# A change to a kernel

A Trainium2 kernel in raw Bass. Each change is traced through the code before it is run; then its result is given, and at the end why.

## The inputs

From the reference program:

~~~python
D_MODEL = 1024
BATCH = 1
SEQ = 512
DEPTH = 1
HGRN_EXPAND = 128
HGRN_WIDTH = D_MODEL
HGRN_HEADS = HGRN_WIDTH // HGRN_EXPAND
HGRN_HEAD_V = HGRN_WIDTH // HGRN_HEADS
HGRN_CHUNK = 16
POOL_WINDOWS = (2, 4, 8, 16)
POOL_GROUPS = len(POOL_WINDOWS)
POOL_WIDTH = D_MODEL
POOL_GROUP_DIM = POOL_WIDTH // POOL_GROUPS
D_FF = 4 * D_MODEL
IN_COLS = 4 * HGRN_WIDTH + POOL_WIDTH + 2 * D_MODEL
DEEPNORM_ALPHA = (2.0 * DEPTH) ** 0.25
DEEPNORM_BETA = (8.0 * DEPTH) ** -0.25
LN_EPS = 1e-5
RMS_EPS = 1e-6
DEPTH_2 = 2
HEAD_DIM = 64
FOX_HEADS = 8
RET_HEADS = 8
FOX_WIDTH = FOX_HEADS * HEAD_DIM
RET_WIDTH = RET_HEADS * HEAD_DIM
EVEN_MIX_WIDTH = FOX_WIDTH + RET_WIDTH
FOX_Q_BLOCK = 128
RET_CHUNK = 128
EVEN_SIZES = (FOX_WIDTH, FOX_WIDTH, FOX_WIDTH, FOX_HEADS, RET_WIDTH, RET_WIDTH, RET_WIDTH, EVEN_MIX_WIDTH)
EVEN_IN = sum(EVEN_SIZES)
EVEN_SPLITS = tuple(int(v) for v in np.cumsum(EVEN_SIZES)[:-1])
NSA_HEADS = 16
NSA_KV_GROUPS = 4
N_BRANCH = 3
CMP_BLOCK = 32
def setup_inputs(seed=0):
    out = dict(first_inputs(seed))
    for name, value in second_inputs(seed + 1).items():
        if name != "x":
            out[name + "_2"] = value
    return out
def setup_inputs(seed=0):
    import zlib
    import numpy as np
    out = dict(_drawn_inputs(seed))
    spreads = {}
    factors = {'lb_logits': 5.079,
     'hgrn_norm_g': 6.294,
     'pool_scale': 3.667,
     'even_b_f_2': 41.875,
     'even_gn_g_2': 2.906,
     'odd_norm_g_2': 3.447,
     'odd_b_gate_2': 7.003,
     'odd_pe_k_2': 8.0,
     'odd_pe_v_2': 3.591}
    for name, (base, spread) in spreads.items():
        noise = np.random.default_rng([zlib.crc32(name.encode()), seed]).standard_normal(out[name].shape)
        drawn = base * np.exp(spread * noise) if base else spread * noise
        out[name] = __import__('jax').numpy.asarray(drawn.astype(out[name].dtype))
    for name, factor in factors.items():
        out[name] = (out[name] * factor).astype(out[name].dtype)
    return out
~~~

## The kernel

This version passes the check below. Parts that the changes do not touch are left out, as marked.

~~~python
from contextlib import ExitStack
import numpy as np
import concourse.bass as bass
from concourse import mybir
F32 = mybir.dt.float32
U32 = mybir.dt.uint32
F16 = mybir.dt.float16
ALU = mybir.AluOpType
ACT = mybir.ActivationFunctionType
AX_X = mybir.AxisListType.X
RMAX = bass.bass_isa.ReduceOp.max
P = 128
SEQ = 512
DM = 1024
TT = SEQ // P
KC = DM // P
SLOTW = 256
NSLOT = 3
NHIGH = 2
# ... lines 20 to 25 left out
HD = 64
NH = 16
NG = 4
NC = 31
LN_EPS = 1e-5
RMS_EPS = 1e-6
GN_EPS = 1e-5
ALPHA = 2.0 ** 0.25
# ... lines 34 to 50 left out
    tok = (np.arange(TT)[None, :] * P + p[:, None])[:, :, None]
# ... lines 52 to 60 left out
    c["eps"] = np.tile(np.array([LN_EPS, RMS_EPS, GN_EPS, 1.0], np.float32), (P, 1))
    lg = np.log(1.0 - 2.0 ** (-5.0 - np.arange(8)))
    pos = np.arange(SEQ)
    up = np.exp(lg[:, None] * pos[None, :])
    dn = np.exp(-lg[:, None] * pos[None, :]) * HD ** -0.5
# ... lines 66 to 75 left out
def build(nc, a, out):
# ... lines 77 to 79 left out
    with ctx:
        def sb(name, shape, dt=F32):
# ... lines 82 to 84 left out
        wring = sb("wring", [P, NSLOT, KC, SLOTW])
        whigh = sb("whigh", [P, NHIGH, KC, SLOTW], F16)
        xT = sb("xT", [P, KC, SEQ])
        slab = [sb(f"slab{i}", [P, 8, SEQ]) for i in range(6)]
        side = sb("side", [P, 18, SEQ])
        res = side[:, 0:8, :].rearrange("p (t h) n -> p t (h n)", t=TT)
        scr = sb("scr", [P, 6, SEQ])
        ident = sb("ident", [P, P])
# ... lines 93 to 107 left out
        eps = sb("eps", [P, 4])
        stat = sb("stat", [P, TT, 20])
# ... lines 110 to 116 left out
        hbias = sb("hbias", [P, 4])
        ps = [ctx.enter_context(nc.psum_tensor(f"bank{i}", [P, SEQ], F32)) for i in range(8)]
# ... lines 119 to 130 stand in the diff
        stream.append(("wp", a["w_pool"][0].rearrange("g (k p) d -> p (g k) d", p=P), SLOTW, 8))
        add("f", W, 1024, 1024)
# ... lines 133 to 166 left out
        SPLIT = {"pool", "gb", "f", "q", "v", "og", "ga", "wa", "up0", "up1", "up2", "up3", "qf", "kf", "vf", "fl", "qr",
                 "kr", "vr", "ze", "kc", "vc", "ks", "kw", "vs", "vw", "gl", "qo", "zo"}
        split_slots = [i for i, (key, *_) in enumerate(stream) if key in SPLIT]
        NSPLIT = len(split_slots)
        wexp = sb("wexp", [P, NSPLIT])
        wsc = sb("wsc", [P, NSPLIT])
        winv = sb("winv", [P, NSPLIT])
        INPUTS = ("tr0", "gated", "ln1", "rms_e", "rms_o")
        xexp = sb("xexp", [P, 8])
        xsc = sb("xsc", [P, 8])
# ... lines 177 to 186 left out
        def slot_at(key, slot):
            return [i for i, (k, *_) in enumerate(stream) if k == key][slot]
        def split_index(key, slot=0):
# ... lines 190 to 202 left out
        w_in = [sem(f"w_in{j}") for j in range(NSLOT)]
        x_in = [sem(f"x_in{t}") for t in range(TT)]
        act_chain = sem("act_chain")
        dve_chain = sem("dve_chain")
        S = {}
        mm_done, act_read, dve_read = sem("mm_done"), sem("act_read"), sem("dve_read")
# ... lines 209 to 225 stand in the diff
                counted[stage + kind] = (s, n)
                n += results
        def s_(name):
            if name in counted:
                return counted[name][0]
            if name not in S:
                S[name] = sem(name)
            return S[name]
        def n_(name, n):
            return n + (counted[name][1] if name in counted else 0)
        def counter():
            counts = {}
            def own(s):
                counts[s] = counts.get(s, 0) + 1
                return counts[s]
# ... lines 241 to 260 left out
        gain = {
            "ln1": (scr[:, 2:4, :], a["ln1_g"]), "ln1_b": (scr[:, 4:6, :], a["ln1_b"]),
            "ln2": (scr[:, 2:4, :], a["ln2_g"]), "ln2_b": (scr[:, 4:6, :], a["ln2_b"]),
            "rms_e": (slab[1][:, 0:2, :], a["even_norm_g_2"]), "rms_o": (slab[0][:, 0:2, :], a["odd_norm_g_2"]),
            "rms_f": (bytok(slab[4])[:, 2:4, 512:DM], a["final_g_2"].rearrange("(o n) -> o n", o=1)),
        }
        pooledT, mixT, kT, qT, vslab, gateT = slab
        xhalves = halves(xT[:, :, :])
# ... lines 269 to 271 left out
        normed = bytok(slab[5])
# ... lines 273 to 288 left out
        w2 = [side[:, 10, 128 * i:128 * i + 128].rearrange("p (k n) -> p k n", k=2) for i in (0, 1)]
# ... lines 290 to 310 left out
        FOX, NSA = Att("fox", 8, 1), Att("nsa", NH, 2)
        SCR_S = 4
        TPB = ps[3:6]
# ... lines 314 to 377 left out
        def _(pe):
            at = [0]
            def slot(key):
                i = at[0]
                assert stream[i][0] == key, (stream[i][0], key)
                at[0] += 1
                if key in SPLIT:
                    n = split_slots.index(i)
                    pe.wait_ge(s_("w_low"), n + 1)
                    return whigh[:, n % NHIGH, :, :], low_of(i)
                pe.wait_ge(w_in[i % NSLOT], 16 * (i // NSLOT + 1))
                return wring[:, i % NSLOT, :, :]
            def feat_tile(name, w, wcol, src, bank, width=P):
                (wh, wl), (xh, xl) = w, src
                for k in range(KC):
                    pe.matmul(bank, wh[:, k, wcol:wcol + width], xh[:, k, :], start=k == 0, stop=False)
# ... lines 394 to 406 stand in the diff
                    for t in range(TT):
# ... lines 408 to 437 stand in the diff
                Q = [qT[:, h, :]] + [side[:, 9 * b + 5 + i, :] for i in range(4)]
                for i in range(6):
                    r = 6 * h + i
                    if r >= 4:
                        h0, i0 = divmod(r - 4, 6)
# ... lines 443 to 446 left out
                    bank = SA[r % 4]
                    pe.wait_ge(s_("hg_lv"), 6 * h + min(i + 1, 5) + (i >= 4))
                    if i < 4:
                        kk, qq = (kT[:, h, :], Q[0]) if i == 0 else (K[i - 1], Q[i - 1])
                        for j in range(TT):
                            mm = pe.matmul(bank[:, j * P:(j + 1) * P], kk[:, j * P:(j + 1) * P],
                                           qq[:, j * P:(j + 1) * P], start=True, stop=True)
                    elif i == 4:
                        pe.matmul(bank[:, 0:P], K[3][:, 0:P], Q[3][:, P:2 * P], start=True, stop=True)
                        pe.matmul(bank[:, P:3 * P], K[4][:, 0:P], Q[4][:, 2 * P:4 * P], start=True, stop=True)
                        mm = pe.matmul(bank[:, 3 * P:4 * P], K[3][:, 2 * P:3 * P], Q[3][:, 3 * P:4 * P],
# ... lines 458 to 579 left out
            def compressed_attention():
                for g in range(NG + 1):
                    if g < NG:
                        if g >= 2:
                            pe.wait_ge(s_("cs_ev"), 4 * (g - 1))
                        for hg in range(4):
                            h = 4 * g + hg
                            r = h % 2 * HD
                            for t in range(TT):
                                c = (hg // 2 * TT + t) * NC
                                mm = pe.matmul(SA[2 * (g % 2) + hg % 2][:, c:c + NC], NSA.q(h, t), kcmp[r:r + HD, g * NC:(g + 1) * NC],
                                               start=True, stop=True)
                        mm.then_inc(s_("cs_mm"), 1)
                    if g >= 1:
                        pe.wait_ge(s_("cs_p"), g)
                        for hg in range(4):
# ... lines 596 to 598 left out
                            for t in range(TT):
                                c = (hg * TT + t) * NC
# ... lines 601 to 607 stand in the diff
            feat("gb", 8, xhalves, SB)
            pe.wait_ge(s_("pool_ev"), n_("pool_ev", 8))
            w = slot("wp")
            for m in range(8):
# ... lines 612 to 614 left out
                for k in range(2):
                    mm = pe.matmul(SA[m % 4][:, :], w[:, m // 2 * 2 + k, m % 2 * P:(m % 2 + 1) * P],
# ... lines 617 to 647 left out
            pe.wait_ge(s_("gated"), 8)
# ... lines 649 to 671 stand in the diff
            w = slot("fl")
            pe.wait_ge(s_("kf_ev"), n_("kf_ev", 4))
            feat_tile("fl", w, 0, xhalves, SA[0][0:8, :], width=8)
            pe.wait_ge(s_("vf_ev"), n_("vf_ev", 8))
            feat("qr", 4, xhalves, SB)
# ... lines 677 to 687 left out
            pe.wait_ge(s_("fox_y"), 4)
# ... lines 689 to 699 stand in the diff
            feat("ks", 2, xhalves, SA)
            feat("kw", 2, xhalves, SB)
            pe.wait_ge(s_("ks_ev"), n_("ks_ev", 2))
            tok("vs", 1, xhalves, SA)
# ... lines 704 to 716 left out
            pe.wait_ge(s_("kw_ev"), n_("kw_ev", 2))
# ... lines 718 to 724 stand in the diff
            own = counter()
            def ev(name, n, dst, func=ACT.Copy, bank=None, **kw):
# ... lines 727 to 737 stand in the diff
                                   scale=xsc[:, c:c + 1]).then_inc(s_("x_high"), 1)
            def high(i):
                if i < len(stream) and stream[i][0] in SPLIT:
                    n, m = split_slots.index(i), stream[i][2]
                    if n >= NHIGH:
                        key, _, _, results = stream[split_slots[n - NHIGH]]
                        act.wait_ge(s_(key + "_mm"), n_(key + "_mm", results))
                    act.wait_ge(s_("w_scale"), n + 1)
                    act.activation(whigh[:, n % NHIGH, :, 0:m], wring[:, i % NSLOT, :, 0:m], ACT.Copy,
                                   scale=wsc[:, n:n + 1]).then_inc(s_("w_high"), 1)
            def period(key, slot=0):
                high(slot_at(key, slot) + 1)
            def rstd(name, kind, t):
                act.wait_ge(s_(name + "_v"), n_(name + "_v", t + 1))
                v = stat[:, t, 16:17]
                e, sc = (0, 1.0) if kind == "ln" else (1, 1.0 / DM)
                act.activation(v, v, ACT.Ln, bias=eps[:, e:e + 1], scale=sc).then_inc(act_chain, 1)
# ... lines 755 to 768 stand in the diff
                if m % 2 == 0:
                    period("pool", m // 2)
                if m >= 2:
                    act.wait_ge(s_("pooled"), m - 1)
                ev("pool", m, vpad[m % 2][:, CH:], bank=SA[m % 4][:, :], scale=undo("pool", m // 2))
# ... lines 774 to 844 left out
            for h in range(HEADS_H + 2):
# ... lines 846 to 849 left out
                if h < HEADS_H:
                    ev("og", h, gateT[:, h, :], ACT.Sigmoid, bank=SB[2][:, :], scale=undo("og", h // 2))
                    high(first_og + h + 1)
                if h >= 2:
                    act.wait_ge(s_("gate_x"), h - 1)
                    act.activation(ghalves[0][:, h - 2, :], qT[:, h - 2, :], ACT.Copy, scale=xsc[:, 1:2]).then_inc(s_("gate_high"), 1)
                if 1 <= h <= HEADS_H:
# ... lines 857 to 867 stand in the diff
                        period(f"up{b}", m // 2)
# ... lines 869 to 882 stand in the diff
                ev("qf", m, slab[0][:, m, :], bank=SB[m][:, :], scale=undo_q("qf", m // 2))
            for m in range(4):
                if m % 2 == 0:
                    period("kf", m // 2)
# ... lines 887 to 894 left out
            ins = act.activation(frow[0], SA[0][0:8, :], ACT.Identity, bias=bf_[:, 0:1], scale=undo("fl", 0)[0:8, :])
# ... lines 896 to 966 left out
            for h in range(8):
                for j in range(TT):
# ... lines 969 to 971 left out
                    act.activation(pT(h)[:, j, j * P:], SA[j][:, j * P:], ACT.Copy).then_inc(s_("rt_ea"), 1)
# ... lines 973 to 975 left out
                if h % 2 == 1 and h >= 3:
# ... lines 977 to 988 stand in the diff
                    act.wait_ge(s_(name + "_mm"), n_(name + "_mm", m + 1))
                    bank = (SA, SB)[x][m]
                    for o in range(2):
                        r = slice(o * HD, o * HD + HD)
                        act.activation(a2[x][0:HD, 2 * m + o, :], bank[r, :], ACT.Copy, scale=undo(name, 0)[r, :])
                        ins = act.activation(a2[x][HD:P, 2 * m + o, 0:SEQ - 1], bank[r, 1:SEQ], ACT.Copy, scale=undo(name, 0)[r, :])
                    ins.then_inc(s_(name + "_ev"), 1)
                    act.wait_ge(s_(name + "_ev"), own(s_(name + "_ev")))
            for x in range(2):
# ... lines 998 to 1001 left out
                for m in range(2):
                    c = 2 * x + m
                    banks = (SA, SB)[x]
                    act.activation(hbias[:, c:c + 1], banks[2 + m][:, 0:1], ACT.Copy).then_inc(act_chain, 1)
                    act.wait_ge(act_chain, own(act_chain))
                    act.activation(hsig[:, 128 * c:128 * c + NG * NC], banks[m][:, 0:NG * NC], ACT.Sigmoid,
                                   bias=hbias[:, c:c + 1]).then_inc(s_("hid_sg"), 1)
# ... lines 1009 to 1047 left out
            for g in range(NG + 1):
                if g < NG:
                    act.wait_ge(s_("cs_d"), g + 1)
                    act.activation(csc[g % 2], csc[g % 2], ACT.Exp, scale=-1.0).then_inc(s_("cs_e"), 1)
                    act.wait_ge(s_("cs_e"), own(s_("cs_e")))
                if g >= 1:
                    for hg in range(4):
                        n = 4 * (g - 1) + hg
                        act.wait_ge(s_("ct_mm"), n + 1)
# ... lines 1057 to 1065 stand in the diff
            def scale_of(e, sc, inv, factor):
                dve.tensor_scalar(e, e, LEAST, None, ALU.max).then_inc(dve_chain, 1)
# ... lines 1068 to 1074 left out
                dve.reciprocal(sc, e).then_inc(dve_chain, 1)
# ... lines 1076 to 1096 left out
            def measure(i):
                if i < len(stream) and stream[i][0] in SPLIT:
                    key, _, m, _ = stream[i]
                    n = split_slots.index(i)
                    c = slice(n, n + 1)
                    dve.wait_ge(w_in[i % NSLOT], 16 * (i // NSLOT + 1))
                    dve.tensor_reduce(wsc[:, c], wring[:, i % NSLOT, :, 0:m], mybir.AxisListType.XY, ALU.max,
                                      apply_absolute_value=True).then_inc(s_("w_max"), 1)
                    dve.wait_ge(s_("w_all"), n + 1)
                    x = input_of(i)
                    last = scale_of(wexp[:, c], wsc[:, c], winv[:, c], xinv[:, x:x + 1])
                    if key in QSLOTS:
                        q = QSLOTS[key] + i - first_slot(key)
                        last = dve.tensor_scalar(invq[:, q:q + 1], winv[:, c], float(P) ** -0.5 if key == "q" else -HD ** -0.5,
                                                 None, ALU.mult)
                    last.then_inc(s_("w_scale"), 1)
                    dve.wait_ge(s_("w_scale"), own(s_("w_scale")))
            def low(i):
                if i < len(stream) and stream[i][0] in SPLIT:
                    n, m = split_slots.index(i), stream[i][2]
                    dve.wait_ge(s_("w_high"), n + 1)
                    dve.scalar_tensor_tensor(low_of(i)[:, :, 0:m], wring[:, i % NSLOT, :, 0:m], wsc[:, n:n + 1],
                                             whigh[:, n % NHIGH, :, 0:m], ALU.mult, ALU.subtract).then_inc(s_("w_low"), 1)
            def before(key, slot=0):
# ... lines 1121 to 1130 stand in the diff
                                             xhalves[0][:, 4 * h:4 * h + 4, t * P:(t + 1) * P], ALU.mult,
# ... lines 1132 to 1181 stand in the diff
                dve.wait_ge(x_in[t], 16)
                dve.tensor_reduce(xmax[:, t:t + 1], res[:, t, :], AX_X, ALU.max, apply_absolute_value=True).then_inc(dve_chain, 1)
                dve.wait_ge(dve_chain, own(dve_chain))
# ... lines 1185 to 1191 stand in the diff
            dve.wait_ge(consts_in, NCONST)
            dve.tensor_reduce(xmax[:, 1:2], ng[:, :], AX_X, ALU.max, apply_absolute_value=True).then_inc(s_("x_max"), 1)
# ... lines 1194 to 1269 left out
            def hgrn_levels(h):
                b = h % 2
                K = [side[:, 9 * b + i, :] for i in range(5)]
                Q = [qT[:, h, :]] + [side[:, 9 * b + 5 + i, :] for i in range(4)]
# ... lines 1274 to 1359 left out
            for m in range(8):
# ... lines 1361 to 1364 left out
                dve.scalar_tensor_tensor(kT[:, m, :], SB[m % 4][:, :], undo("wa", m // 2), kT[:, m, :], ALU.mult, ALU.mult).then_inc(dve_chain, 1)
                dve.wait_ge(dve_chain, own(dve_chain))
                dve.tensor_tensor(mixT[:, m, :], mixT[:, m, :], kT[:, m, :], ALU.add).then_inc(s_("wa_ev"), 1)
                dve.wait_ge(s_("wa_ev"), own(s_("wa_ev")))
                if m % 2 == 1:
# ... lines 1370 to 1377 stand in the diff
                        before(f"up{b}", m // 2)
                    dve.wait_ge(s_(f"up{b}_ev"), n_(f"up{b}_ev", m + 1))
                    if m == 0 and b >= 2:
                        dve.wait_ge(s_(f"dn{b - 2}_mm"), n_(f"dn{b - 2}_mm", 16))
# ... lines 1382 to 1384 left out
                    if m % 2 == 1:
                        after(f"up{b}", m // 2)
                if b == 3:
# ... lines 1388 to 1398 stand in the diff
                        before(name, m // 2)
                    dve.wait_ge(s_(name + "_mm"), n_(name + "_mm", m + 1))
                    dve.scalar_tensor_tensor(slab[1][:, o + m, :], banks[m][:, :], undo(name, m // 2), slab[3][:, o + m, :],
                                             ALU.mult, ALU.mult).then_inc(s_(name + "_ev"), 1)
# ... lines 1403 to 1473 left out
                dve.tensor_tensor(A.y(m), ob[:, :], slab[5][:, m, :], ALU.mult).then_inc(s_(n + "_y"), 1)
# ... lines 1475 to 1495 left out
            dve.tensor_tensor(scr[:, 1, :], scr[:, 0, :], SB[2][:, :], ALU.subtract).then_inc(s_("rt_cen"), 1)
# ... lines 1497 to 1499 left out
            dve.wait_ge(dve_chain, own(dve_chain))
            dve.tensor_tensor(slab[2][:, 4 + ret_out, :], scr[:, 4, :], slab[5][:, 4 + ret_out, :], ALU.mult)\
# ... lines 1502 to 1509 stand in the diff
                    after(key, i)
            for x in range(2):
# ... lines 1512 to 1524 left out
                dve.scalar_tensor_tensor(gates[:, t, :], SA[t][:, 0:48], undo("gl", 0), bgate[:, :], ALU.mult, ALU.add).then_inc(s_("gl_ev"), 1)
# ... lines 1526 to 1532 left out
            for g in range(NG):
# ... lines 1534 to 1553 left out
                dve.reciprocal(rc, sm).then_inc(dve_chain, 1)
# ... lines 1555 to 1559 left out
                dve.wait_ge(dve_chain, own(dve_chain))
                x4 = csc[b].rearrange("p (h n) -> p h n", h=4)
# ... lines 1562 to 1569 stand in the diff
    "even_norm_g_2": None, "even_w_in_2": None, "even_b_f_2": None, "even_gn_g_2": None, "even_w_out_2": None,
    "odd_norm_g_2": None, "odd_w_in_2": None, "odd_b_gate_2": None, "odd_pe_k_2": None, "odd_pe_v_2": None,
# ... lines 1572 to 1588 left out
~~~

## The check

Each version is built for the chip and then run in the instruction-level simulator with its race detector on. The run must end, and the outputs must be finite and agree with the reference within bounds. A version can fail by a data race, a semaphore race, a deadlock, NaN or inf, wrong values, a read of memory that it has not written, or a refusal by the build. The simulator fills memory that was never written with NaN and refuses most reads of bytes that still belong to an earlier tile.

## Change 1, to the kernel above

~~~diff
--- before.py
+++ after.py
@@ -119,12 +119,14 @@
         SA, SB = ps[0:4], ps[4:8]
         block = ctx.enter_context(nc.Block())
         stream = []
+        PAIRED = {"o1", "dn3", "oe", "oo"}
         def cols(w, c0, n=SLOTW):
             return w[:, c0:c0 + n].rearrange("(k p) n -> p k n", p=P)
         def add(key, w, c0, n, tiles=2):
             for i, c in enumerate(range(0, n, SLOTW)):
                 m = min(SLOTW, n - c)
-                stream.append((key, cols(w, c0 + c, m), m, tiles * (i + 1)))
+                last = 15 if key in PAIRED and i == 2 else tiles * (i + 1)
+                stream.append((key, cols(w, c0 + c, m), m, last))
         W = a["w_in"][0]
         add("pool", W, 4096, 1024)
         add("gb", W, 6144, 1024)
@@ -209,17 +211,17 @@
         mlp = [(f"{x}{b}", n) for b in range(4) for x, n in (("up", 8), ("dn", 16))]
         counted = {}
         for s, kind, stages in (
-            (mm_done, "_mm", [("tr0", 8), ("pool", 8), ("gb", 8), ("wp", 8), ("f", 8), ("q", 8), ("v", 16), ("wa", 8), ("o1", 16), ("ln1", 8), *mlp, ("rms_e", 8), ("qf", 4), ("kf", 4),
-                              ("vf", 8), ("fl", 1), ("qr", 4), ("kr", 4), ("vr", 8), ("ze", 8), ("oe", 16), ("rms_o", 8),
+            (mm_done, "_mm", [("tr0", 8), ("pool", 8), ("gb", 8), ("wp", 8), ("f", 8), ("q", 8), ("v", 16), ("wa", 8), ("o1", 16), *mlp, ("qf", 4), ("kf", 4),
+                              ("vf", 8), ("fl", 1), ("qr", 4), ("kr", 4), ("vr", 8), ("ze", 8), ("oe", 16),
                               ("kc", 2), ("vc", 2), ("ck", 2), ("cv", 2), ("cmp", 2), ("ks", 2), ("kw", 2), ("vs", 4),
                               ("vw", 4), ("gl", 4), ("qo", 8), ("zo", 8), ("oo", 16)]),
             (act_read, "_ev", [("pool", 8), ("gb", 8), ("f", 8), ("v", 16),
                                *[x for x in mlp if x[0][0] == "u"], ("qf", 4), ("kf", 4), ("vf", 8), ("fl", 1),
                                ("vr", 8), ("kc", 2), ("vc", 2), ("cmp", 2), ("ks", 2), ("kw", 2), ("vs", 4),
                                ("vw", 4), ("qo", 8)]),
-            (dve_read, "_ev", [("tr0", 8), ("wp", 8), ("q", 8), ("wa", 8), ("o1", 16), ("ln1", 8),
-                               *[x for x in mlp if x[0][0] == "d"], ("rms_e", 8), ("qr", 4),
-                               ("kr", 4), ("ze", 8), ("oe", 16), ("rms_o", 8), ("gl", 4), ("zo", 8), ("oo", 16)]),
+            (dve_read, "_ev", [("tr0", 8), ("wp", 8), ("q", 8), ("wa", 8), ("o1", 16),
+                               *[x for x in mlp if x[0][0] == "d"], ("qr", 4),
+                               ("kr", 4), ("ze", 8), ("oe", 16), ("gl", 4), ("zo", 8), ("oo", 16)]),
         ):
             n = 0
             for stage, results in stages:
@@ -394,13 +396,25 @@
                     pe.matmul(bank, wh[:, k, wcol:wcol + width], xl[:, k, :], start=False, stop=False)
                     mm = pe.matmul(bank, wl[:, k, wcol:wcol + width], xh[:, k, :], start=False, stop=k == KC - 1)
                 mm.then_inc(s_(name + "_mm"), 1)
-            def feat(name, nm, src, banks):
-                for n in range(nm):
+            def feat(name, nm, src, banks, first=0):
+                for n in range(first, nm):
                     if n >= 4:
                         pe.wait_ge(s_(name + "_ev"), n_(name + "_ev", n - 3))
                     if n % 2 == 0:
                         w = slot(name)
                     feat_tile(name, w, n % 2 * P, src, banks[n % 4][:, :])
+            def tok_tile(name, w, t, src, bank):
+                tt = slice(t * P, (t + 1) * P)
+                for k in range(KC):
+                    if name in SPLIT:
+                        (wh, wl), (xh, xl) = w, src
+                        width = bank.shape[-1]
+                        pe.matmul(bank, xh[:, k, tt], wh[:, k, 0:width], start=k == 0, stop=False)
+                        pe.matmul(bank, xh[:, k, tt], wl[:, k, 0:width], start=False, stop=False)
+                        mm = pe.matmul(bank, xl[:, k, tt], wh[:, k, 0:width], start=False, stop=k == KC - 1)
+                    else:
+                        mm = pe.matmul(bank, src[:, k, tt], w[:, k, :], start=k == 0, stop=k == KC - 1)
+                mm.then_inc(s_(name + "_mm"), 1)
             def tok(name, nslots, src, banks, width=SLOTW):
                 for s in range(nslots):
                     w = slot(name)
@@ -408,30 +422,49 @@
                         n = s * TT + t
                         if n >= 4:
                             pe.wait_ge(s_(name + "_ev"), n_(name + "_ev", n - 3))
-                        bank, tt = banks[n % 4][:, 0:width], slice(t * P, (t + 1) * P)
+                        tok_tile(name, w, t, src, banks[n % 4][:, 0:width])
+            def turn_tile(name, src, banks, t):
+                for h in range(2):
+                    n = 2 * t + h
+                    if n >= 4:
+                        pe.wait_ge(s_(name + "_ev"), n_(name + "_ev", n - 3))
+                    for j in range(4):
+                        mm = pe.transpose(banks[n % 4][:, j * P:(j + 1) * P],
+                                          src[:, t, (4 * h + j) * P:(4 * h + j + 1) * P], ident[:, :])
+                    mm.then_inc(s_(name + "_mm"), 1)
+            def tok_and_norm(name, src, banks, norm, nsrc, nbanks, lag, key, fbanks):
+                tok(name, 2, src, banks)
+                w2, w3 = slot(name), slot(name)
+                for t in range(TT):
+                    for s, w in enumerate((w2, w3)):
+                        n = 8 + 2 * t + s
+                        pe.wait_ge(s_(name + "_ev"), n_(name + "_ev", n - 3))
+                        tok_tile(name, w, t, src, banks[n % 4][:, 0:SLOTW])
+                    if norm and t >= lag:
+                        pe.wait_ge(s_(norm + "_y"), t - lag + 1)
+                        turn_tile(norm, nsrc, nbanks, t - lag)
+                if not norm:
+                    return
+                for t in range(TT - lag, TT - 1):
+                    pe.wait_ge(s_(norm + "_y"), t + 1)
+                    turn_tile(norm, nsrc, nbanks, t)
+                pe.wait_ge(s_(name + "_ev"), n_(name + "_ev", 16))
+                pe.wait_ge(s_(norm + "_ev"), n_(norm + "_ev", 6))
+                wh, wl = slot(key)
+                xh, xl = xhalves
+                for part in (slice(0, 3 * P), slice(3 * P, SEQ)):
+                    if part.start > 0:
+                        pe.wait_ge(s_(norm + "_y"), TT)
+                        turn_tile(norm, nsrc, nbanks, TT - 1)
+                        pe.wait_ge(s_(norm + "_ev"), n_(norm + "_ev", 8))
+                    for m in range(2):
                         for k in range(KC):
-                            if name in SPLIT:
-                                (wh, wl), (xh, xl) = w, src
-                                pe.matmul(bank, xh[:, k, tt], wh[:, k, 0:width], start=k == 0, stop=False)
-                                pe.matmul(bank, xh[:, k, tt], wl[:, k, 0:width], start=False, stop=False)
-                                mm = pe.matmul(bank, xl[:, k, tt], wh[:, k, 0:width], start=False, stop=k == KC - 1)
-                            else:
-                                mm = pe.matmul(bank, src[:, k, tt], w[:, k, 0:width], start=k == 0, stop=k == KC - 1)
-                        mm.then_inc(s_(name + "_mm"), 1)
-            def turn(name, src, banks):
-                for t in range(TT):
-                    if name == "tr0":
-                        pe.wait_ge(x_in[t], 16)
-                    else:
-                        pe.wait_ge(s_(name + "_y"), n_(name + "_y", t + 1))
-                    for h in range(2):
-                        n = 2 * t + h
-                        if n >= 4:
-                            pe.wait_ge(s_(name + "_ev"), n_(name + "_ev", n - 3))
-                        for j in range(4):
-                            mm = pe.transpose(banks[n % 4][:, j * P:(j + 1) * P],
-                                              src[:, t, (4 * h + j) * P:(4 * h + j + 1) * P], ident[:, :])
-                        mm.then_inc(s_(name + "_mm"), 1)
+                            bank, ww = fbanks[m][:, part], slice(m * P, (m + 1) * P)
+                            pe.matmul(bank, wh[:, k, ww], xh[:, k, part], start=k == 0, stop=False)
+                            pe.matmul(bank, wh[:, k, ww], xl[:, k, part], start=False, stop=False)
+                            mm = pe.matmul(bank, wl[:, k, ww], xh[:, k, part], start=False, stop=k == KC - 1)
+                        if part.start > 0:
+                            mm.then_inc(s_(key + "_mm"), 1)
             def hgrn_scores(h):
                 b = h % 2
                 K = [side[:, 9 * b + i, :] for i in range(5)]
@@ -601,7 +634,9 @@
                                 mm = pe.transpose(SB[n % 4][0:NC, t * P:(t + 1) * P], csc[(g - 1) % 2][:, c:c + NC], ident[:, :])
                             mm.then_inc(s_("ct_mm"), 1)
             pe.wait_ge(ident_in, 16)
-            turn("tr0", res, SB)
+            for t in range(TT):
+                pe.wait_ge(x_in[t], 16)
+                turn_tile("tr0", res, SB, t)
             pe.wait_ge(s_("tr0_ev"), n_("tr0_ev", 8))
             feat("pool", 8, xhalves, SA)
             pe.wait_ge(consts_in, NCONST)
@@ -649,23 +684,17 @@
             feat("wa", 8, ghalves, SB)
             pe.wait_ge(s_("ga_ev"), n_("ga_ev", 8))
             pe.wait_ge(s_("wa_ev"), n_("wa_ev", 8))
-            tok("o1", 4, mixT, SA)
-            turn("ln1", res, SB)
+            tok_and_norm("o1", mixT, SA, "ln1", res, SB, 1, "up0", SA)
             for b in range(4):
-                if b == 0:
-                    pe.wait_ge(s_("ln1_ev"), n_("ln1_ev", 8))
-                    pe.wait_ge(s_("o1_ev"), n_("o1_ev", 16))
-                else:
+                if b > 0:
                     pe.wait_ge(s_(f"up{b - 1}_ev"), n_(f"up{b - 1}_ev", 8))
                     pe.wait_ge(s_(f"dn{b - 1}_ev"), n_(f"dn{b - 1}_ev", 16))
-                feat(f"up{b}", 8, xhalves, SA)
+                feat(f"up{b}", 8, xhalves, SA, first=0 if b else 2)
                 pe.wait_ge(s_(f"hid{b}"), 8)
-                tok(f"dn{b}", 4, slab[2 * (b % 2)], SB)
-            pe.wait_ge(s_("up3_ev"), 8)
-            turn("rms_e", normed, SA)
-            pe.wait_ge(s_("rms_e_ev"), n_("rms_e_ev", 8))
-            pe.wait_ge(s_("dn3_ev"), 16)
-            feat("qf", 4, xhalves, SB)
+                if b < 3:
+                    tok(f"dn{b}", 4, slab[2 * (b % 2)], SB)
+            tok_and_norm("dn3", slab[2], SB, "rms_e", normed, SA, 2, "qf", SB)
+            feat("qf", 4, xhalves, SB, first=2)
             feat("kf", 4, xhalves, SA)
             pe.wait_ge(s_("qf_ev"), n_("qf_ev", 4))
             tok("vf", 2, xhalves, SB)
@@ -689,11 +718,7 @@
             pe.wait_ge(s_("fox_te"), len(FOX.steps))
             retention()
             pe.wait_ge(s_("yr"), 4)
-            tok("oe", 4, slab[2], SA)
-            turn("rms_o", normed, SB)
-            pe.wait_ge(s_("rms_o_ev"), n_("rms_o_ev", 8))
-            pe.wait_ge(s_("oe_ev"), n_("oe_ev", 16))
-            feat("kc", 2, xhalves, SA)
+            tok_and_norm("oe", slab[2], SA, "rms_o", normed, SB, 1, "kc", SA)
             feat("vc", 2, xhalves, SB)
             compress()
             pe.wait_ge(s_("cmp_ev"), n_("cmp_ev", 2))
@@ -718,7 +743,7 @@
             attention(NSA)
             pe.wait_ge(s_("nsa_y"), 8)
             pe.wait_ge(s_("nsa_te"), len(NSA.steps))
-            tok("oo", 4, slab[1], SA)
+            tok_and_norm("oo", slab[1], SA, None, None, None, 0, None, None)
             assert at[0] == len(stream)
         @block.scalar
         def _(act):
@@ -727,11 +752,56 @@
                 act.wait_ge(s_(name + "_mm"), n_(name + "_mm", n + 1))
                 act.activation(dst, bank, func, **kw).then_inc(s_(name + "_ev"), 1)
                 act.wait_ge(s_(name + "_ev"), own(s_(name + "_ev")))
-            def turned(name, banks):
+            def turned(name, banks, t):
                 c = INPUTS.index(name)
                 act.wait_ge(s_("x_scale"), c + 1)
-                for n in range(8):
-                    t, h = divmod(n, 2)
+                for h in range(2):
+                    n = 2 * t + h
+                    act.wait_ge(s_(name + "_mm"), n_(name + "_mm", n + 1))
+                    act.activation(xhalves[0][:, 4 * h:4 * h + 4, t * P:(t + 1) * P],
+                                   banks[n % 4][:, :].rearrange("p (j n) -> p j n", j=4), ACT.Copy,
+                                   scale=xsc[:, c:c + 1]).then_inc(s_("x_high"), 1)
+            def high(i):
+                if i < len(stream) and stream[i][0] in SPLIT:
+                    n, m = split_slots.index(i), stream[i][2]
+                    if n >= NHIGH:
+                        key, _, _, results = stream[split_slots[n - NHIGH]]
+                        act.wait_ge(s_(key + "_mm"), n_(key + "_mm", results))
+                    act.wait_ge(s_("w_scale"), n + 1)
+                    act.activation(whigh[:, n % NHIGH, :, 0:m], wring[:, i % NSLOT, :, 0:m], ACT.Copy,
+                                   scale=wsc[:, n:n + 1]).then_inc(s_("w_high"), 1)
+            def period(key, slot=0):
+                high(slot_at(key, slot) + 1)
+            def root(name, kind, t):
+                act.wait_ge(s_(name + "_v"), t + 1)
+                c = 16 if kind == "ln" else 17
+                e, sc = (0, 1.0) if kind == "ln" else (1, 1.0 / DM)
+                act.activation(stat[:, t, c:c + 1], stat[:, t, c:c + 1], ACT.Sqrt, bias=eps[:, e:e + 1],
+                               scale=sc).then_inc(s_(name + "_r"), 1)
+            def squares(name, t, x):
+                act.wait_ge(s_(x), t + 1)
+                act.activation(scr[:, 0:2, :].rearrange("p a n -> p (a n)"), res[:, t, :], ACT.Square,
+                               accum_out=stat[:, t, 17:18]).then_inc(s_(name + "_v"), 1)
+            def norms(ln, rms, banks, key, x=None):
+                lag = 2 if ln and rms else 1
+                for t in range(TT):
+                    if ln:
+                        root(ln, "ln", t)
+                    if rms:
+                        squares(rms, t, x or ln + "_y")
+                        root(rms, "rms", t)
+                    if banks and t >= lag:
+                        turned(rms or ln, banks, t - lag)
+                    if key and t == 2:
+                        high(slot_at(key, 0))
+                if banks:
+                    for t in range(TT - lag, TT):
+                        turned(rms or ln, banks, t)
+            def turned(name, banks, t):
+                c = INPUTS.index(name)
+                act.wait_ge(s_("x_scale"), c + 1)
+                for h in range(2):
+                    n = 2 * t + h
                     act.wait_ge(s_(name + "_mm"), n_(name + "_mm", n + 1))
                     act.activation(xhalves[0][:, 4 * h:4 * h + 4, t * P:(t + 1) * P],
                                    banks[n % 4][:, :].rearrange("p (j n) -> p j n", j=4), ACT.Copy,
@@ -755,14 +825,10 @@
                 act.wait_ge(act_chain, own(act_chain))
                 act.activation(v, v, ACT.Exp, scale=-0.5).then_inc(s_(name + "_r"), 1)
                 act.wait_ge(s_(name + "_r"), own(s_(name + "_r")))
-            def squares(name, t):
-                act.wait_ge(s_(name + "_x"), n_(name + "_x", t + 1))
-                act.activation(scr[:, 0:2, :].rearrange("p a n -> p (a n)"), res[:, t, :], ACT.Square,
-                               accum_out=stat[:, t, 16:17]).then_inc(s_(name + "_v"), 1)
-                act.wait_ge(s_(name + "_v"), own(s_(name + "_v")))
             for dst, src in const_loads:
                 act.dma_start(dst, src, allow_slow_non_contiguous=True).then_inc(consts_in, 16)
-            turned("tr0", SB)
+            for t in range(TT):
+                turned("tr0", SB, t)
             high(0)
             act.wait_ge(s_("pads"), 1)
             for m in range(8):
@@ -857,11 +923,7 @@
                     hgrn_square(h - 1)
             for i in range(4):
                 period("wa", i)
-            for i in range(4):
-                period("o1", i)
-            for t in range(TT):
-                rstd("ln1", "ln", t)
-            turned("ln1", SB)
+            norms("ln1", None, SB, "up0")
             for b in range(4):
                 for m in range(8):
                     if m % 2 == 0:
@@ -869,14 +931,10 @@
                     if m >= 2 or b > 0:
                         act.wait_ge(s_(f"hid{b}" if m >= 2 else f"hid{b - 1}"), n_(f"hid{b}" if m >= 2 else f"hid{b - 1}", m - 1 if m >= 2 else 7 + m))
                     ev(f"up{b}", m, scr[:, m % 2, :], ACT.Relu, bank=SA[m % 4][:, :], scale=undo(f"up{b}", m // 2))
-                for i in range(4):
-                    period(f"dn{b}", i)
-            for t in range(TT):
-                rstd("ln2", "ln", t)
-            for t in range(TT):
-                squares("rms_e", t)
-                rstd("rms_e", "rms", t)
-            turned("rms_e", SA)
+                if b < 3:
+                    for i in range(4):
+                        period(f"dn{b}", i)
+            norms("ln2", "rms_e", SA, "qf")
             for m in range(4):
                 if m % 2 == 0:
                     period("qf", m // 2)
@@ -977,12 +1035,7 @@
                     pair_stats((h - 3) // 2)
             pair(3)
             pair_stats(3)
-            for i in range(4):
-                period("oe", i)
-            for t in range(TT):
-                squares("rms_o", t)
-                rstd("rms_o", "rms", t)
-            turned("rms_o", SB)
+            norms(None, "rms_o", SB, "kc", x="oe_x")
             for x, name in enumerate(("kc", "vc")):
                 period(name)
                 for m in range(2):
@@ -1057,9 +1110,7 @@
                         act.activation(pcmp(n), SB[n % 4][0:NC, :], ACT.Copy).then_inc(s_("ct_ev"), 1)
                         act.wait_ge(s_("ct_ev"), own(s_("ct_ev")))
             attention(NSA)
-            for t in range(TT):
-                squares("rms_f", t)
-                rstd("rms_f", "rms", t)
+            norms(None, "rms_f", None, None, x="oo_x")
         @block.vector
         def _(dve):
             own = counter()
@@ -1121,10 +1172,10 @@
                 low(slot_at(key, slot) + 1)
             def after(key, slot=0):
                 measure(slot_at(key, slot) + 2)
-            def turned_low(name, banks, ns):
+            def turned_low(name, banks, t):
                 i = INPUTS.index(name)
-                for n in ns:
-                    t, h = divmod(n, 2)
+                for h in range(2):
+                    n = 2 * t + h
                     dve.wait_ge(s_("x_high"), 8 * (i - (i > 0)) + n + 1)
                     dve.scalar_tensor_tensor(xhalves[1][:, 4 * h:4 * h + 4, t * P:(t + 1) * P],
                                              banks[n % 4][:, :].rearrange("p (j n) -> p j n", j=4), xsc[:, i:i + 1],
@@ -1132,50 +1183,68 @@
                                              ALU.subtract).then_inc(s_(name + "_ev"), 1)
             def folded(x):
                 return x.rearrange("p (a n) -> p a n", a=2)
-            def norm(name, kind, dst, banks=None):
-                dve.wait_ge(s_(name + "_gain"), 16)
-                g = gain[name][0]
-                if kind == "ln":
-                    dve.wait_ge(s_(name + "_b_gain"), 16)
+            def layer_norm(name, t):
+                x = folded(res[:, t, :])
+                for i in range(2):
+                    ins = dve.bn_stats(stat[:, t, 6 * i:6 * i + 6], res[:, t, i * 512:(i + 1) * 512])
+                ins.then_inc(dve_chain, 1)
+                dve.wait_ge(dve_chain, own(dve_chain))
+                dve.bn_aggr(stat[:, t, 15:17], stat[:, t, 0:12]).then_inc(s_(name + "_v"), 1)
+                dve.wait_ge(s_(name + "_v"), t + 1)
+                dve.scalar_tensor_tensor(x, x, stat[:, t, 15:16], gain[name][0], ALU.subtract, ALU.mult).then_inc(dve_chain, 1)
+                scaled = own(dve_chain)
+                dve.wait_ge(s_(name + "_r"), t + 1)
+                dve.reciprocal(stat[:, t, 16:17], stat[:, t, 16:17]).then_inc(dve_chain, 1)
+                dve.wait_ge(dve_chain, own(dve_chain))
+                dve.scalar_tensor_tensor(x, x, stat[:, t, 16:17], gain[name + "_b"][0], ALU.mult, ALU.add).then_inc(s_(name + "_y"), 1)
+            def rms_norm(name, dst, t):
+                dve.wait_ge(s_(name + "_r"), t + 1)
+                dve.reciprocal(stat[:, t, 17:18], stat[:, t, 17:18]).then_inc(dve_chain, 1)
+                dve.wait_ge(dve_chain, own(dve_chain))
+                dve.scalar_tensor_tensor(folded(dst[:, t, :]), folded(res[:, t, :]), stat[:, t, 17:18], gain[name][0],
+                                         ALU.mult, ALU.mult).then_inc(s_(name + "_y"), 1)
+            def add(name, n, s, t, banks, alpha):
+                dve.wait_ge(s_(name + "_mm"), n_(name + "_mm", n + 1))
+                r = res[:, t, s * SLOTW:(s + 1) * SLOTW]
+                dve.scalar_tensor_tensor(r, r, alpha, banks[n % 4][:, 0:SLOTW], ALU.mult, ALU.add).then_inc(s_(name + "_ev"), 1)
+            def add_into(name, banks, alpha):
+                for s in range(4):
+                    before(name, s)
                     for t in range(TT):
-                        st = stat[:, t, 0:12].rearrange("p (a b) -> p a b", a=2)
-                        for i in range(2):
-                            ins = dve.bn_stats(st[:, i, :], res[:, t, i * 512:(i + 1) * 512])
-                        ins.then_inc(dve_chain, 1)
-                        dve.wait_ge(dve_chain, own(dve_chain))
-                        dve.bn_aggr(stat[:, t, 15:17], stat[:, t, 0:12]).then_inc(s_(name + "_v"), 1)
-                        dve.wait_ge(s_(name + "_v"), own(s_(name + "_v")))
+                        add(name, 4 * s + t, s, t, banks, alpha)
+                    after(name, s)
+            def add_and_norm(name, banks, alpha, ln, rms, dst, nbanks, key):
+                for s in range(2):
+                    for t in range(TT):
+                        add(name, 4 * s + t, s, t, banks, alpha)
+                for g in ([ln, ln + "_b"] if ln else []) + ([rms] if rms else []):
+                    dve.wait_ge(s_(g + "_gain"), 16)
                 for t in range(TT):
-                    dve.wait_ge(s_(name + "_r"), n_(name + "_r", t + 1))
-                    if kind == "ln":
-                        dve.tensor_scalar(res[:, t, :], res[:, t, :], stat[:, t, 15:16], stat[:, t, 16:17],
-                                          ALU.subtract, ALU.mult).then_inc(dve_chain, 1)
-                        dve.wait_ge(dve_chain, own(dve_chain))
-                        dve.tensor_tensor(folded(res[:, t, :]), folded(res[:, t, :]), g, ALU.mult).then_inc(dve_chain, 1)
-                        dve.wait_ge(dve_chain, own(dve_chain))
-                        ins = dve.tensor_tensor(folded(res[:, t, :]), folded(res[:, t, :]), gain[name + "_b"][0], ALU.add)
+                    for s in (2, 3):
+                        add(name, 8 + 2 * t + s - 2, s, t, banks, alpha)
+                    dve.wait_ge(s_(name + "_ev"), n_(name + "_ev", 10 + 2 * t))
+                    if ln:
+                        layer_norm(ln, t)
                     else:
-                        ins = dve.scalar_tensor_tensor(folded(dst[:, t, :]), folded(res[:, t, :]), stat[:, t, 16:17], g,
-                                                       ALU.mult, ALU.mult)
-                    ins.then_inc(s_(name + "_y"), 1)
-                    if banks and t >= 1:
-                        turned_low(name, banks, range(2 * t - 2, 2 * t))
-                if banks:
-                    turned_low(name, banks, range(6, 8))
-            def add_into(name, banks, alpha, done=None):
-                for n in range(16):
-                    s, t = divmod(n, TT)
-                    if t == 0:
-                        before(name, s)
-                    dve.wait_ge(s_(name + "_mm"), n_(name + "_mm", n + 1))
-                    r = res[:, t, s * SLOTW:(s + 1) * SLOTW]
-                    ins = dve.scalar_tensor_tensor(r, r, alpha, banks[n % 4][:, 0:SLOTW], ALU.mult, ALU.add)
-                    ins.then_inc(s_(name + "_ev"), 1)
-                    if t == TT - 1:
-                        after(name, s)
-                dve.wait_ge(s_(name + "_ev"), n_(name + "_ev", 16))
-                if done:
-                    dve.sem_inc(s_(done), TT)
+                        dve.sem_inc(s_(name + "_x"), 1)
+                    if rms and t >= 1:
+                        rms_norm(rms, dst, t - 1)
+                    if key and t == 1:
+                        measure(slot_at(key, 0))
+                    if key and t == 3:
+                        low(slot_at(key, 0))
+                    lag = 2 if ln and rms else 1
+                    if nbanks and t >= lag + 1:
+                        turned_low(rms or ln, nbanks, t - lag - 1)
+                if rms and ln:
+                    turned_low(rms, nbanks, 1)
+                if rms:
+                    rms_norm(rms, dst, TT - 1)
+                if nbanks:
+                    turned_low(rms or ln, nbanks, 2)
+                    turned_low(rms or ln, nbanks, 3)
+                if key:
+                    measure(slot_at(key, 0) + 1)
             dve.memset(pads[:, 0:4 * PADW], 0.0).then_inc(s_("pads"), 1)
             dve.wait_ge(s_("pads"), own(s_("pads")))
             for t in range(TT):
@@ -1185,7 +1254,8 @@
             dve.tensor_reduce(xmax[:, 0:1], xmax[:, 0:4], AX_X, ALU.max).then_inc(s_("x_max"), 1)
             dve.wait_ge(s_("x_all"), 1)
             input_scale("tr0")
-            turned_low("tr0", SB, range(8))
+            for t in range(TT):
+                turned_low("tr0", SB, t)
             measure(0)
             low(0)
             measure(1)
@@ -1370,8 +1440,7 @@
                     after("wa", m // 2)
             norm_bound("ln1")
             dve.wait_ge(s_("x_again"), 16 * TT)
-            add_into("o1", SA, ALPHA)
-            norm("ln1", "ln", res, SB)
+            add_and_norm("o1", SA, ALPHA, "ln1", None, None, SB, "up0")
             for b in range(4):
                 for m in range(8):
                     if m % 2 == 0:
@@ -1388,11 +1457,9 @@
                     norm_bound("rms_e")
                 if b == 0:
                     dve.wait_ge(s_("ln1_mm"), n_("ln1_mm", 8))
-                add_into(f"dn{b}", SB, ALPHA if b == 0 else 1.0)
-            norm("ln2", "ln", res)
-            dve.wait_ge(s_("ln2_y"), TT)
-            dve.sem_inc(s_("rms_e_x"), TT)
-            norm("rms_e", "rms", normed, SA)
+                if b < 3:
+                    add_into(f"dn{b}", SB, ALPHA if b == 0 else 1.0)
+            add_and_norm("dn3", SB, 1.0, "ln2", "rms_e", normed, SA, "qf")
             def decayed(name, banks, o):
                 for m in range(4):
                     if m % 2 == 0:
@@ -1502,8 +1569,7 @@
                 .then_inc(s_("yr"), 1)
             dve.wait_ge(s_("yr"), own(s_("yr")))
             norm_bound("rms_o")
-            add_into("oe", SA, 1.0, done="rms_o_x")
-            norm("rms_o", "rms", normed, SB)
+            add_and_norm("oe", SA, 1.0, None, "rms_o", normed, SB, "kc")
             for key, slots in (("kc", 1), ("vc", 1), ("ck", 2)):
                 for i in range(slots):
                     before(key, i)
@@ -1562,8 +1628,7 @@
                 dve.tensor_tensor(x4, x4, cmask.unsqueeze(1).to_broadcast([P, 4, TT * NC]), ALU.mult).then_inc(s_("cs_p"), 1)
                 dve.wait_ge(s_("cs_p"), own(s_("cs_p")))
             attention(NSA)
-            add_into("oo", SA, 1.0, done="rms_f_x")
-            norm("rms_f", "rms", res)
+            add_and_norm("oo", SA, 1.0, None, "rms_f", res, None, None)
 _INS = {
     "x": None, "w_in": None, "lb_logits": None, "hgrn_norm_g": None, "w_a": None, "w_pool": None, "pool_scale": None,
     "w_out": None, "ln1_g": None, "ln1_b": None, "w_up": None, "w_down": None, "ln2_g": None, "ln2_b": None,
~~~

### Trace

1. Hunks in order.
- Stream: for `PAIRED` keys, slot 2 gets result count 15.
- Counters: `ln1`, `rms_e`, `rms_o` leave `mm_done` and `dve_read` and get semaphores of their own.
- PE: `feat` gains `first`. `tok_tile`, `turn_tile`, `tok_and_norm` replace `tok`'s body, `turn` and the separate calls for o1, dn3, oe, oo. The first slot of up0, qf, kc is computed in column parts 0:384 and 384:512.
- ACT: `turned` goes per t. `root` (Sqrt, stat 16 or 17), `squares` into stat 17, and `norms` are added.
- DVE: `turned_low` goes per t. `layer_norm`, `rms_norm`, `add`, `add_and_norm` replace `norm`; `add_into` loses its last wait.

2. Does count 15 free the weight slot correctly? Slots 2 and 3 run as n = 8+2t+s. Slot 2's last tile is n=14, count 15; slot 3's is n=15, count 16. Slot 1 still ends at 8. The lines that add these keys and the loader are left out. On printed lines the count matches the last read.

3. Ring space, with NSLOT 3: `w2, w3 = slot(name), slot(name)` holds two slots, and the next key's slot 0 takes the ring place of slot 1, free at count 8. `measure(slot_at(key, 0))` at t=1 can therefore get its `w_in`. The final `measure(... + 1)` needs count 15, and PE gets there without it.

4. Shared counters. PE issues 16 o1 increments, then up0's two. The ln1 transposes between them now increment a separate `ln1_mm`, so `n_("up0_mm", ...)` with ln1 removed is right. `dve_read` is the same. `x_high` bases are 8, 16, 24 for ln1, rms_e, rms_o, which match 8·(i−1) for i = 2, 3, 4.

5. Deadlock in o1/ln1 (lag 1)?
- t=0: PE tiles 8, 9. DVE adds, LN: `ln1_v` 1, ACT root 1, `ln1_y` 1.
- t=1: PE tiles 10, 11 wait ev 7, 8, then y≥1, turn 0. DVE adds 10, 11, LN, y 2, measure. ACT root 1, turned 0.
- t=2: PE tiles, y≥2, turn 1. DVE LN 2, turned_low 0. ACT root 2, turned 1, high.
- t=3: PE tiles 14, 15, y≥3, turn 2 (n=4 waits `ln1_ev` 1, met). DVE LN 3 needs root 3; ACT reaches it, since `high` only needs the t=1 measure. Then low, turned_low 1.
- Tail: turned_low 2 gives `ln1_ev` 6, PE runs part one, turns t=3, gets ev 8 and runs part two. This closes.

6. dn3 (lag 2). DVE t=1: LN 1, `rms_norm` 0. PE t=2 tiles precede the wait on `rms_e_y` 1. ACT t=2: turned 0, then high. DVE t=3: LN 3, rms_norm 2, low, turned_low 0, then turned_low 1. PE's tail turns t=2 on y 3. DVE then does rms_norm 3, turned_low 2, and PE gets `rms_e_ev` 6. LN 3's `ln2_r` 4 comes from ACT after turned 0, whose transposes exist. No cycle appears.

7. oe (rms only, lag 1). `oe_x` t+1 follows `wait_ge(..., 10 + 2 * t)`, so the sequencer's increment stands behind landed adds. DVE's rms_norm 0 sits after adds 10, 11, which PE issues before waiting on `rms_o_y` 1. ACT's t=2 squares needs `oe_x` 3, raised before rms_norm 1, and the t=3 tiles follow turn 1. This also ends.

8. `add_into` dropped its ev-16 wait. Can dn1 read res stale from dn0? PE waits `dn0_ev` 16 before up1, and DVE's dn1 adds wait `dn1_mm`, which follows. The same holds for dn3 after dn2. For dn0 after ln1, `ln1_mm` 8 is waited, and PE passed `ln1_y` 4.

9. Same-engine reads in `layer_norm`. The Trainium skill's Vector page says the DRAIN after every DVE op does not make a same-engine read-after-write safe. The first STT and the reciprocal both increment dve_chain; `scaled = own(dve_chain)` consumes one count, so the next wait covers both. The last STT has no self-wait, but `rms_norm` reads it only after `rms_e_r`, which ACT raises after `ln2_y`.

10. ACT: squares increments `_v`, root waits it, DVE waits `_r`, then reciprocates. Stat 17 lies within width 20. Root writes 16 while DVE reads 15: disjoint. The Square dump in scr[:, 0:2] follows `ln2_y`, after hid3's DVE reads; gains sit in scr 2:6. The value 1/sqrt(var+eps) equals the old exp(−0.5 ln).

11. Removed PE waits: `up3_ev` before rms_e transposes into SA. `hid3` ≥ 8 implies DVE waited `up3_ev`, so it closes. The waits on 16 evictions before up0, qf, kc moved inside `tok_and_norm`. For ln1, SB was freed by `wa_ev` 8; for rms_o, `rms_o_y` follows both engines' retention work.

12. Split accumulation: does part two's `start` in bank SA[0] destroy columns 0:384? As the PSUM page has it, it clears bits, not data, and part one's groups are closed. Data stays, and only part two increments `_mm`. ACT and DVE write columns 384:512 of xhalves after PE has read 0:384, since the transposes of t=3 that they wait for stand behind part one on PE: ordered, and disjoint.

13. Scaling order. Each removed `before`/`after`/`period` for up0, qf, kc slot 0 has one replacement measure, high and low. Slot 1 is measured at the end, and its high and low come from `period(key, 0)` and `before(key, 0)`. None is doubled. `feat(first=2)` takes slot 1 at n=2.

14. Gain waits now come after eight adds instead of sixteen. The DMA issue lines are left out; nothing printed ties them to a later count. `rms_e_x` and `rms_f_x` lose their increments, and the printed waiters moved to `ln2_y` and `oo_x`.

15. Weighing: no printed line yields a fault. The riskiest new access is the read of xhalves columns 0:384 while t=3 is still being made, closed by `pe.wait_ge(s_(norm + "_ev"), n_(norm + "_ev", 6))`. The residual risk is in the unseen loader and gain code. The forecast is a pass.

Verdict before the run: it passes the check (chance of passing: 80 in 100).

### Result

The version passed the check.

## Why change 1 passed

A near version failed with a data race:

~~~text
RaceCondition: Single-core race (core 0)
READ(wring) without proper synchronization with prior op WRITE(wring) that updates w_in2 to 208, but this READ only waited on w_in2 >= 192. The prior op is SDMA packets on HWDGE queue of SP (qSPDynamicHW) engines 0,1,2,3,4,5,6,7,8,9,10,11,12,13,14,15 (#43 on engine 0).
Prior Instruction I-131 :  SP DMACopy wait:S[mm_done]>=87 out=[dt.float32@wring_set+4096:[[6144, 128], [256, 8], [1, 256]]] in=[dt.float32@in_w_up_set+256:[[4096, 128], [524288, 8], [1, 256]]] queue=qSPDynamicHW mode=Copy oob_is_err=True cce_op=AluOpType.bypass single_packet=False ant_dge_precooked=True  update:S[w_in2]+=16
[cut]
~~~

From that version to this one:

~~~diff
--- before.py
+++ after.py
@@ -212,6 +212,6 @@
         counted = {}
         for s, kind, stages in (
-            (mm_done, "_mm", [("tr0", 8), ("pool", 8), ("gb", 8), ("wp", 8), ("f", 8), ("q", 8), ("v", 16), ("wa", 8), ("o1", 16), ("ln1", 8), *mlp, ("rms_e", 8), ("qf", 4), ("kf", 4),
-                              ("vf", 8), ("fl", 1), ("qr", 4), ("kr", 4), ("vr", 8), ("ze", 8), ("oe", 16), ("rms_o", 8),
+            (mm_done, "_mm", [("tr0", 8), ("pool", 8), ("gb", 8), ("wp", 8), ("f", 8), ("q", 8), ("v", 16), ("wa", 8), ("o1", 16), *mlp, ("qf", 4), ("kf", 4),
+                              ("vf", 8), ("fl", 1), ("qr", 4), ("kr", 4), ("vr", 8), ("ze", 8), ("oe", 16),
                               ("kc", 2), ("vc", 2), ("ck", 2), ("cv", 2), ("cmp", 2), ("ks", 2), ("kw", 2), ("vs", 4),
                               ("vw", 4), ("gl", 4), ("qo", 8), ("zo", 8), ("oo", 16)]),
@@ -220,7 +220,7 @@
                                ("vr", 8), ("kc", 2), ("vc", 2), ("cmp", 2), ("ks", 2), ("kw", 2), ("vs", 4),
                                ("vw", 4), ("qo", 8)]),
-            (dve_read, "_ev", [("tr0", 8), ("wp", 8), ("q", 8), ("wa", 8), ("o1", 16), ("ln1", 8),
-                               *[x for x in mlp if x[0][0] == "d"], ("rms_e", 8), ("qr", 4),
-                               ("kr", 4), ("ze", 8), ("oe", 16), ("rms_o", 8), ("gl", 4), ("zo", 8), ("oo", 16)]),
+            (dve_read, "_ev", [("tr0", 8), ("wp", 8), ("q", 8), ("wa", 8), ("o1", 16),
+                               *[x for x in mlp if x[0][0] == "d"], ("qr", 4),
+                               ("kr", 4), ("ze", 8), ("oe", 16), ("gl", 4), ("zo", 8), ("oo", 16)]),
         ):
             n = 0
~~~

The delicate place is the count that frees a weight slot. `tok_and_norm` issues o1 tiles 8 to 15 as pairs, slots 2 and 3 for each `t`, with ln1 transposes between them. The new `last = 15` says that slot 2 is free once o1's 15th tile, n=14, is done. On `mm_done` this is 72 + 15 = 87, the wait in the message.

That number holds only if nothing but o1 tiles increments `mm_done` between 72 and 88. Taking `("ln1", 8)` out of the shared list gives ln1 its own semaphore, so 87 does mean tile 14.

In the near version ln1 still counted on `mm_done`. Tiles 0 to 11 and the two increments of `turn_tile` for `t` = 0 make 86, and tile 12 makes 87. SP may then load up0's second slot over o1's slot 2, which tile 14 has yet to read. The message shows this: a DMA from `in_w_up_set+256` waits on `mm_done` >= 87 and raises `w_in2` to 208, while the read waited only for 192. The reader is cut; likely it is a PE matmul of o1.

The deciding rule comes from the code: a cumulative count names one result only while its increments arrive in the listed order. The loader's own lines are not printed, but the message shows its wait.

On a chip. No chip run of this version is shown, and a pass in the simulator leaves that open.

The trace in hindsight. The forecast was right. Steps 2 and 4 together decided it: count 15 matches tile n=14, and the transposes between o1 tiles "now increment a separate `ln1_mm`". The trace did not work out what a shared counter would do, 87 reached at tile 12, but it named the protection. Steps 2 and 14 left the loader and gain-load lines open, and step 11's remark on retention rested on left-out lines. The pass settles these doubts for the simulator, and the message shows that the load of up0's second slot waits for 87.

To carry over. When a change interleaves two stages that share one cumulative semaphore, recount which result each waited number now stands for, the weight loader's waits included; give the interleaved stage its own semaphore if the listed order no longer holds.
